# A change to a kernel

A Trainium2 kernel in raw Bass. Each change is traced through the code before it is run; then its result is given, and at the end why.

## The inputs

From the reference program:

~~~python
D_MODEL = 1024
BATCH = 1
SEQ = 512
DEPTH = 2
CTX_LEN = 256
GRID_W = 64
MIX_W = D_MODEL
N_GROUPS = 4
GROUP_W = MIX_W // N_GROUPS
IN_W = 8 * GROUP_W
NA_HEADS = 4
NA_HEAD_DIM = GROUP_W // NA_HEADS
NA_ROWS = 8
NA_COLS = 16
CONV_K = 3
FOURIER_HEADS = 4
FOURIER_DIM = GROUP_W // FOURIER_HEADS
S5_CH = 16
S5_GROUPS = GROUP_W // S5_CH
S5_STATE = 64
PEER_HEADS = 8
PEER_KEYS = 128
PEER_EXPERTS = PEER_KEYS * PEER_KEYS
PEER_TOPK = 16
PEER_QDIM = 256
PEER_HALF = PEER_QDIM // 2
PEER_CHUNK = 128
N_MOD = 6
EPS = 1e-6
NEG = -1e30
kernel_name = "hybrid_natten_conv_fnet_s5_peer_dit"
_drawn_inputs = setup_inputs
def setup_inputs(seed: int = 0) -> dict:
    key = jax.random.key(seed)
    ks = iter(jax.random.split(key, 40))
    f32 = jnp.float32
    def nrm(shape, s):
        return jax.random.normal(next(ks), shape, f32) * s
    D = D_MODEL
    n_idx = jnp.arange(S5_STATE, dtype=f32)
    return {
        "x": nrm((BATCH, SEQ, D), 1.0),
        "c": nrm((BATCH, D), 1.0),
        "ctx": nrm((BATCH, CTX_LEN, D), 1.0),
        "c_ctx": nrm((D,), 1.0),
        "ada_w": nrm((DEPTH, D, N_MOD * D), 0.5 * D ** -0.5),
        "ada_b": nrm((DEPTH, N_MOD * D), 0.02),
        "norm1_g": 1.0 + nrm((DEPTH, D), 0.02),
        "norm2_g": 1.0 + nrm((DEPTH, D), 0.02),
        "w_in": nrm((DEPTH, D, IN_W), D ** -0.5),
        "na_rpb": nrm((DEPTH, NA_HEADS, 2 * NA_ROWS - 1, 2 * NA_COLS - 1), 0.02),
        "conv_w": nrm((DEPTH, CONV_K, GROUP_W), CONV_K ** -0.5),
        "s5_a_re": -0.5 + nrm((DEPTH, 2, S5_GROUPS, S5_STATE), 0.01),
        "s5_a_im": math.pi * n_idx + nrm((DEPTH, 2, S5_GROUPS, S5_STATE), 0.01),
        "s5_b_re": nrm((DEPTH, 2, S5_GROUPS, S5_STATE, S5_CH), (2.0 * S5_CH) ** -0.5),
        "s5_b_im": nrm((DEPTH, 2, S5_GROUPS, S5_STATE, S5_CH), (2.0 * S5_CH) ** -0.5),
        "s5_c_re": nrm((DEPTH, 2, S5_GROUPS, S5_CH, S5_STATE), (2.0 * S5_STATE) ** -0.5),
        "s5_c_im": nrm((DEPTH, 2, S5_GROUPS, S5_CH, S5_STATE), (2.0 * S5_STATE) ** -0.5),
        "s5_log_dt": jax.random.uniform(next(ks), (DEPTH, 2, S5_GROUPS), f32,
                                        minval=math.log(1e-3), maxval=math.log(1e-1)),
        "s5_d": nrm((DEPTH, GROUP_W), 1.0),
        "s5_w_glu": nrm((DEPTH, GROUP_W, GROUP_W), GROUP_W ** -0.5),
        "grp_g": 1.0 + nrm((DEPTH, N_GROUPS, GROUP_W), 0.02),
        "w_out": nrm((DEPTH, MIX_W, D), MIX_W ** -0.5),
        "peer_wq": nrm((DEPTH, D, PEER_HEADS * PEER_QDIM), D ** -0.5),
        "peer_keys": nrm((DEPTH, PEER_HEADS, 2, PEER_KEYS, PEER_HALF), PEER_HALF ** -0.5),
        "peer_u": nrm((DEPTH, PEER_EXPERTS, D), D ** -0.5),
        "peer_v": nrm((DEPTH, PEER_EXPERTS, D), 1.0),
        "final_g": 1.0 + nrm((D,), 0.02),
    }
def setup_inputs(seed=0):
    import zlib
    import numpy as np
    out = dict(_drawn_inputs(seed))
    spreads = {}
    factors = {}
    for name, (base, spread) in spreads.items():
        noise = np.random.default_rng([zlib.crc32(name.encode()), seed]).standard_normal(out[name].shape)
        drawn = base * np.exp(spread * noise) if base else spread * noise
        out[name] = __import__('jax').numpy.asarray(drawn.astype(out[name].dtype))
    for name, factor in factors.items():
        out[name] = (out[name] * factor).astype(out[name].dtype)
    return out
~~~

## The kernel

This version passes the check below. Parts that the changes do not touch are left out, as marked.

~~~python
import math
from contextlib import ExitStack
import numpy as np
import concourse.bass as bass
from concourse import mybir
F32 = mybir.dt.float32
U32 = mybir.dt.uint32
ALU = mybir.AluOpType
ACT = mybir.ActivationFunctionType
AX = mybir.AxisListType
P = 128
D = 1024
KC = D // P
SEQ, CTX = 512, 256
TOK = SEQ + CTX
NT, NTL = TOK // P, SEQ // P
# ... lines 17 to 19 left out
NH, DH = 4, 64
GRID_W, ROWS = 64, SEQ // 64
# ... lines 22 to 25 left out
PH, PK, TOPK = 8, 128, 16
HALVES = 2 * PH
# ... lines 28 to 32 left out
        self.sem, self.n = sem, 0
    def on(self, ins, by=1):
        ins.then_inc(self.sem, by)
        self.n += by
        return self.n
def done(eng, signal, ins):
    eng.wait_ge(signal.sem, signal.on(ins))
class Machine:
    def __init__(self, nc, ctx):
# ... lines 42 to 45 left out
        self.x = ctx.enter_context(nc.sbuf_tensor("x_stream", [P, NT, D], F32))
        self.ident = ctx.enter_context(nc.sbuf_tensor("ident", [P, P], F32))
# ... lines 48 to 50 left out
        self.gate2 = ctx.enter_context(nc.sbuf_tensor("gate2_rows", [P, 2, D], F32))
        self.h = ctx.enter_context(nc.sbuf_tensor("h_tok", [P, NT, D], F32))
# ... lines 53 to 55 left out
        self.big = ctx.enter_context(nc.sbuf_tensor("big", [P, HALVES * TOK], F32))
        self.bank = [ctx.enter_context(nc.psum_tensor(f"bank{i}", [P, 512], F32)) for i in range(8)]
    def part(self, first, pattern, **sizes):
# ... lines 59 to 61 left out
class Stage:
    def __init__(self, m, last=False):
        self.m, self.nc, self.stack, self.last = m, m.nc, ExitStack(), last
# ... lines 65 to 69 left out
    def sem(self, name):
        sem = self.stack.enter_context(self.nc.semaphore(name))
        self.m.spent.append(sem.num)
        return Signal(sem)
    def sb(self, name, shape, dtype=F32):
        return self.stack.enter_context(self.nc.sbuf_tensor(f"{name}_{self.m.stages}", shape, dtype))
    def block(self):
        return self.stack.enter_context(self.nc.Block(no_gpsimd_drain=not self.last))
def bcast(ap, shape):
    return ap.broadcast_to(shape)
# ... lines 80 to 85 left out
def stage_load(m, a):
    nc = m.nc
    with Stage(m) as s:
        loads, c_in, c_out = s.sem("loads_done"), s.sem("cond_loaded"), s.sem("silu_done")
# ... lines 90 to 92 left out
        def _(sp):
            c_in.on(sp.dma_start(raw[:, :, :], a["cond"]), 16)
            loads.on(sp.dma_start(m.x[:, :NTL, :], a["x"].rearrange("(t p) d -> p t d", p=P)), 16)
            loads.on(sp.dma_start(m.x[:, NTL:, :], a["ctx"].rearrange("(t p) d -> p t d", p=P)), 16)
            loads.on(sp.dma_start(m.ident[:, :], a["ident"]), 16)
            loads.on(sp.dma_start(m.pick[:, :, :], a["pick"]), 16)
            loads.on(sp.dma_start(m.iota[:, :], a["iota"]), 16)
            sp.wait_ge(loads.sem, loads.n)
# ... lines 101 to 104 left out
def stage_modulation(m, a, l, rows, ht):
    nc = m.nc
    NB = N_MOD * D // 512
    W = 3
    with Stage(m) as s:
        ring = m.part(0, "w k n", w=W, k=KC, n=512)
        mod = s.sb("mod", [2, N_MOD, D])
        bias = m.h[0:2, :, :]
# ... lines 113 to 118 left out
        biasv = bias[:, :, :].rearrange("a j d -> a (j d)")
# ... lines 120 to 122 left out
        def _(sp):
            for r in range(2):
                small.on(sp.dma_start(bias[r:r + 1, :, :].rearrange("a j d -> a (j d)"), a["ada_b"][l:l + 1, :]), 16)
# ... lines 126 to 135 left out
        def _(pe):
# ... lines 137 to 145 left out
            for st in range(2):
                for b in range(NB):
                    n = st * NB + b
                    if n >= 4:
                        pe.wait_ge(cp.sem, n - 3)
                    bc.on(nc.tensor.matmul(m.bank[4 + n % 4][:, :], m.pick[:, st, :], modv[:, 512 * b:512 * b + 512],
# ... lines 152 to 164 left out
        def _(act):
            for n in range(2 * NB):
                st, b = divmod(n, NB)
                act.wait_ge(bc.sem, n + 1)
                dst = rowv[:, st, 512 * b:512 * b + 512] if b < 10 else m.gate2[:, st, 512 * (b - 10):512 * (b - 9)]
                cp.on(nc.scalar.activation(dst, m.bank[4 + n % 4][:, :], ACT.Copy))
class Norm:
    def __init__(self, s, m, rows, sc, sh, ht, tiles, banks, junk=None):
        self.m, self.rows, self.sc, self.sh, self.ht, self.tiles, self.banks = m, rows, sc, sh, ht, tiles, banks
        self.junk, self.ssq = junk or s.sb("squares", [P, D]), s.sb("ssq", [P, NT])
        self.squared, self.mean, self.root, self.h_done, self.turned, self.copied, self.scaled = (
            s.sem(n) for n in ("squares_done", "mean_done", "root_done", "h_done", "h_transposed", "hT_copied", "h_scaled"))
    def scalar(self, act):
        m, n, ssq = self.m, len(self.tiles), self.ssq
        for t in self.tiles:
            done(act, self.squared, m.nc.scalar.activation(self.junk[:, :], m.x[:, t, :], ACT.Square,
                                                           accum_out=ssq[:, t:t + 1]))
        act.wait_ge(self.mean.sem, 2)
        self.root.on(m.nc.scalar.activation(ssq[:, :n], ssq[:, :n], ACT.Sqrt))
        for i, t in enumerate(self.tiles):
            for c in range(2):
                act.wait_ge(self.turned.sem, 2 * i + c + 1)
                bank = m.bank[self.banks[(2 * i + c) % len(self.banks)]]
                self.copied.on(m.nc.scalar.activation(self.ht[:, 4 * c:4 * c + 4, t * P:(t + 1) * P],
                                                      bank[:, :].rearrange("p (k n) -> p k n", k=4), ACT.Copy))
    def vector(self, dve):
        m, n, ssq, V = self.m, len(self.tiles), self.ssq, self.m.nc.vector
        dve.wait_ge(self.squared.sem, n)
        done(dve, self.mean, V.tensor_scalar(ssq[:, :n], ssq[:, :n], 1.0 / D, EPS, ALU.mult, ALU.add))
        self.mean.on(V.reciprocal(ssq[:, :n], ssq[:, :n]))
        dve.wait_ge(self.root.sem, 1)
        for t in self.tiles:
            st = t // NTL
            done(dve, self.scaled, V.scalar_tensor_tensor(out=m.h[:, t, :], in0=m.x[:, t, :], scalar=ssq[:, t:t + 1],
                                                          in1=self.rows[:, st, self.sc, :], op0=ALU.mult, op1=ALU.mult))
            self.h_done.on(V.tensor_tensor(m.h[:, t, :], m.h[:, t, :], self.rows[:, st, self.sh, :], ALU.add))
        dve.wait_ge(self.h_done.sem, n)
    def tensor(self, pe):
        m, banks = self.m, self.banks
        for i, t in enumerate(self.tiles):
            pe.wait_ge(self.h_done.sem, i + 1)
            for c in range(2):
                u = 2 * i + c
                if u >= len(banks):
                    pe.wait_ge(self.copied.sem, u - len(banks) + 1)
                for k in range(4):
                    last = m.nc.tensor.transpose(m.bank[banks[u % len(banks)]][:, k * P:(k + 1) * P],
                                                 m.h[:, t, (4 * c + k) * P:(4 * c + k + 1) * P], m.ident[:, :])
                self.turned.on(last)
        pe.wait_ge(self.copied.sem, 2 * len(self.tiles))
class Project:
    def __init__(self, s, m, w_view, groups, ht, places, banks):
        self.m, self.w, self.groups, self.ht, self.places, self.banks = m, w_view, groups, ht, places, banks
        self.loaded = [s.sem(f"w_loaded{j}") for j in range(len(places))]
        self.used, self.multiplied, self.copied = s.sem("w_used"), s.sem("product_done"), s.sem("product_copied")
        self.u_pe = self.u_act = 0
    def outs(self, g):
        _col, dst, feat, spans = self.groups[g]
        if feat:
            return [(dst[:, b, t0:t0 + n], b, t0, n) for b in range(2) for t0, n in spans]
        return [(dst[:, t, :], None, t * P, GW) for t in spans]
    def sync(self, sp):
        W = len(self.places)
        for g, (col, *_r) in enumerate(self.groups):
            if g >= W:
                sp.wait_ge(self.used.sem, g - W + 1)
            self.loaded[g % W].on(sp.dma_start(self.places[g % W], self.w[:, :, GW * col:GW * (col + 1)]), 16)
    def tensor_group(self, pe, g):
        nc, W, NB = self.m.nc, len(self.places), len(self.banks)
        w = self.places[g % W]
        pe.wait_ge(self.loaded[g % W].sem, 16 * (g // W + 1))
        for _dst, b, t0, n in self.outs(g):
            if self.u_pe >= NB:
                pe.wait_ge(self.copied.sem, self.u_pe - NB + 1)
            bank = self.m.bank[self.banks[self.u_pe % NB]]
            for k in range(KC):
                lhs, rhs = (self.ht[:, k, t0:t0 + P], w[:, k, :]) if b is None \
                    else (w[:, k, b * P:(b + 1) * P], self.ht[:, k, t0:t0 + n])
                last = nc.tensor.matmul(bank[:, :n], lhs, rhs, start=(k == 0), stop=(k == KC - 1))
            self.multiplied.on(last)
            self.u_pe += 1
        pe.wait_ge(self.multiplied.sem, self.u_pe)
        self.used.on(pe.nop())
    def scalar_group(self, act, g):
        for dst, _b, _t0, n in self.outs(g):
            act.wait_ge(self.multiplied.sem, self.u_act + 1)
            bank = self.m.bank[self.banks[self.u_act % len(self.banks)]]
            self.copied.on(self.m.nc.scalar.activation(dst, bank[:, :n], ACT.Copy))
            self.u_act += 1
def stage_inputs(m, a, l, rows, groups, w_view, ht, seeds, tmp, wide, lc, base):
    nc = m.nc
    with Stage(m) as s:
        norm = Norm(s, m, rows, SC1, SH1, ht, list(range(NT)), (0, 1, 2, 3))
        w = s.sb("w_ring", [P, 2, KC, GW])
        proj = Project(s, m, w_view, groups, ht, [w[:, j, :, :] for j in range(2)], (4, 5, 6, 7))
        s5 = S5Weights(s, m, a, l, seeds, tmp, wide, lc, base)
        block = s.block()
        @block.sync
        def _(sp):
            s5.sync(sp)
            proj.sync(sp)
        @block.scalar
        def _(act):
            norm.scalar(act)
            for g in range(len(groups)):
                proj.scalar_group(act, g)
        @block.vector
        def _(dve):
            norm.vector(dve)
            s5.vector(dve)
        @block.tensor
        def _(pe):
# ... lines 277 to 282 stand in the diff
    with Stage(m) as s:
        bias = s.sb("pos_bias", [P, NH, 16, GRID_W])
        falling = ht[:, 0:6, :].rearrange("p k t -> p (k t)")[:, 0:NH * 16 * GRID_W] \
# ... lines 286 to 303 stand in the diff
            loads.on(sp.dma_start(flip[:, :], a["flip"]), 16)
            for h in range(NH):
                for half in range(2):
                    src = bass.AP(tensor=a["rpb"].tensor,
                                  offset=((l * NH + h) * rows + 1 - half) * pad,
                                  ap=[[1, GRID_W], [pad, 16], [1, GRID_W]])
# ... lines 310 to 406 stand in the diff
    nc = m.nc
    with Stage(m) as s:
        z = s.sb("conv_z", [P, 2, TOK + 4])
        w = s.sb("conv_w", [P, 2, 3])
        loads, ch, fin = s.sem("conv_w_loaded"), s.sem("conv_chain"), s.sem("conv_done")
        tp, cp = s.sem("conv_transposed"), s.sem("conv_copied")
        spans = spans_of(tiles)
        block = s.block()
        @block.sync
        def _(sp):
            loads.on(sp.dma_start(w[:, :, :], a["conv_w"][l]), 16)
        @block.vector
        def _(dve):
            for n in range(2):
                ch.on(nc.vector.memset(z[:, n, :], 0.0))
            dve.wait_ge(ch.sem, ch.n)
            dve.wait_ge(loads.sem, 16)
            for f in range(2):
                for st, t0, n in spans:
                    z0 = t0 + 1 + 2 * st
                    t = slice(t0, t0 + n)
                    done(dve, ch, nc.vector.tensor_tensor(z[:, f, z0:z0 + n], cc[:, f, t], cx[:, f, t], ALU.mult))
                    done(dve, ch, nc.vector.tensor_scalar(cx[:, f, t], z[:, f, z0 - 1:z0 - 1 + n], w[:, f, 0:1], None, ALU.mult))
                    for j in (1, 2):
                        done(dve, ch, nc.vector.scalar_tensor_tensor(out=cx[:, f, t], in0=z[:, f, z0 - 1 + j:z0 - 1 + j + n],
                                                                     scalar=w[:, f, j:j + 1], in1=cx[:, f, t],
                                                                     op0=ALU.mult, op1=ALU.add))
                    fin.on(nc.vector.tensor_tensor(cx[:, f, t], cx[:, f, t], cb[:, f, t], ALU.mult))
        @block.tensor
        def _(pe):
            pe.wait_ge(fin.sem, 2 * len(spans))
            for i, t in enumerate(tiles):
                for f in range(2):
                    last = nc.tensor.transpose(m.bank[i][:, f * P:(f + 1) * P], cx[:, f, t * P:(t + 1) * P], m.ident[:, :])
                tp.on(last)
        @block.scalar
        def _(act):
            for i, t in enumerate(tiles):
                act.wait_ge(tp.sem, i + 1)
                cp.on(nc.scalar.activation(y[:, t, GW:2 * GW], m.bank[i][:, 0:GW], ACT.Copy))
def stage_fourier(m, a, fz, y, tiles):
    nc = m.nc
    with Stage(m) as s:
        tab = [s.sb("dft_lat", [P, NTL, 2, SEQ]), s.sb("dft_ctx", [P, NT - NTL, 2, CTX])]
        ch = s.sb("dft_channels", [P, 2, P])
        pf = s.sb("dft_positions", [P, 2, 2, TOK])
        loads, mm, cp, om, oc = (s.sem(n) for n in ("dft_loaded", "pos_mm", "pos_copied", "chan_mm", "four_copied"))
        spans = spans_of(tiles)
        block = s.block()
        first = [(st, t0, n, f, c) for st, t0, n in spans for f in range(2) for c in range(2)]
        @block.sync
        def _(sp):
            loads.on(sp.dma_start(ch[:, :, :], a["dft_chan"]), 16)
            loads.on(sp.dma_start(tab[0][:, :, :, :], a["dft_lat"]), 16)
            if len(spans) > 1:
                loads.on(sp.dma_start(tab[1][:, :, :, :], a["dft_ctx"]), 16)
        @block.tensor
        def _(pe):
            pe.wait_ge(loads.sem, loads.n)
            for i, (st, t0, n, f, c) in enumerate(first):
                if i >= 4:
                    pe.wait_ge(cp.sem, i - 3)
                for lt in range(n // P):
                    last = nc.tensor.matmul(m.bank[i % 4][:, :n], fz[:, t0 // P + lt, f * P:(f + 1) * P],
                                            tab[st][:, lt, c, :], start=(lt == 0), stop=(lt == n // P - 1))
                mm.on(last)
            pe.wait_ge(cp.sem, len(first))
            for i, t in enumerate(tiles):
                if i >= 4:
                    pe.wait_ge(oc.sem, i - 3)
                for f in range(2):
                    for c in range(2):
                        last = nc.tensor.matmul(m.bank[4 + i % 4][:, f * P:(f + 1) * P], pf[:, f, c, t * P:(t + 1) * P],
                                                ch[:, c, :], start=(c == 0), stop=(c == 1))
                om.on(last)
        @block.scalar
        def _(act):
            for i, (st, t0, n, f, c) in enumerate(first):
                act.wait_ge(mm.sem, i + 1)
                cp.on(nc.scalar.activation(pf[:, f, c, t0:t0 + n], m.bank[i % 4][:, :n], ACT.Copy))
            for i, t in enumerate(tiles):
                act.wait_ge(om.sem, i + 1)
                oc.on(nc.scalar.activation(y[:, t, 2 * GW:3 * GW], m.bank[4 + i % 4][:, 0:GW], ACT.Copy))
# ... lines 490 to 492 left out
class S5Weights:
    def __init__(self, s, m, a, l, seeds, tmp, wide, lc, base):
# ... lines 495 to 501 left out
        self.loads, self.chain, self.placed = s.sem("s5_loaded"), s.sem("s5_chain"), s.sem("s5_placed")
    def sync(self, sp):
        a, l = self.a, self.l
        self.loads.on(sp.dma_start(self.pr[:, :, :], a["s5_params"][l]), 16)
        self.loads.on(sp.dma_start(self.bw[:, :, :, :], a["s5_b"][l]), 16)
        self.loads.on(sp.dma_start(self.cw[:, :, :, :], a["s5_c"][l]), 16)
    def vector(self, dve):
        V = self.m.nc.vector
        ch, wd, loads, K = self.chain, self.placed, self.loads, 10
# ... lines 511 to 513 left out
        def tt(o, x, z, op):
            done(dve, ch, V.tensor_tensor(o, x, z, op))
        def ts(o, x, s1, op0, s2=None, op1=None):
            done(dve, ch, V.tensor_scalar(o, x, s1, s2, op0, op1) if op1 else V.tensor_scalar(o, x, s1, None, op0))
        def stt(o, x, c, z, op0, op1):
            done(dve, ch, V.scalar_tensor_tensor(out=o, in0=x, scalar=c, in1=z, op0=op0, op1=op1))
# ... lines 520 to 530 left out
        dve.wait_ge(loads.sem, loads.n)
# ... lines 532 to 537 left out
        done(dve, ch, V.reciprocal(dt, dt))
# ... lines 539 to 565 left out
        done(dve, ch, V.reciprocal(den, den))
# ... lines 567 to 574 left out
        wide_f = lambda f: bcast(f.unsqueeze(2), [P, UNITS, 16])
# ... lines 576 to 604 left out
        done(dve, ch, V.memset(base[:, 0, :, 0:1], 1.0))
        done(dve, ch, V.memset(base[:, 1, :, 0:1], 0.0))
        n, j = 1, 0
        while n < BASE:
            c0, s0 = base[:, 0, :, 0:n], base[:, 1, :, 0:n]
            E = [bcast(seeds[:, j, q, :].unsqueeze(2), [P, UNITS, n]) for q in range(2)]
# ... lines 611 to 616 left out
def stage_s5(m, a, l, u, y, tiles, seeds, radius, wide, lc, base, ht):
    nc = m.nc
    order = [d * 8 + 4 * f + j for f in range(2) for d in range(2) for j in range(4)]
    with Stage(m) as s:
        tab = ht[:, 0:4, :].rearrange("p (a c) t -> p a c t", a=2)
        bu = ht[:, 4:8, :].rearrange("p (a c) t -> p a c t", a=2)
        wr, g_, pr = (m.part(i, "q t", q=q, t=TOK) for i, q in ((0, 2), (2 * TOK, 2), (4 * TOK, 4)))
        yf = m.part(8 * TOK, "f t", f=2, t=TOK)
        gl, sg = (m.part(10 * TOK + i * 2 * GW, "f n", f=2, n=GW) for i in (0, 1))
# ... lines 626 to 628 left out
        loads, tp, lbc, tb, bm, be, ch, pd, ym, tch = (s.sem(n) for n in (
# ... lines 630 to 637 left out
        def _(sp):
            loads.on(sp.dma_start(dsk[:, :], a["s5_d"][l]), 16)
            loads.on(sp.dma_start(gl, a["s5_w_glu"][l].rearrange("(f p) n -> p f n", p=P)), 16)
        @block.gpsimd
        def _(pool):
            G = nc.gpsimd
            for i, un in enumerate(order):
# ... lines 645 to 648 left out
                done(pool, tch, G.tensor_copy(sn[:, 0:BASE], base[:, 1, un, :]))
                n, j = BASE, BASE.bit_length() - 1
                while n < TOK:
                    w = min(n, TOK - n)
                    E = [seeds[:, j, q, un:un + 1] for q in range(3)]
                    for out, a0, e0, a1, e1 in ((c, c, 0, sn, 2), (sn, c, 1, sn, 0)):
                        tch.on(G.tensor_scalar(tt_[:, 0, :w], a0[:, 0:w], E[e0], 1.0, ALU.mult, ALU.mult))
                        done(pool, tch, G.tensor_scalar(tt_[:, 1, :w], a1[:, 0:w], E[e1], 1.0, ALU.mult, ALU.mult))
                        last = G.tensor_tensor(out[:, n:n + w], tt_[:, 0, :w], tt_[:, 1, :w], ALU.add)
                        if n + w < TOK or out is c:
                            done(pool, tch, last)
# ... lines 660 to 662 left out
        def _(pe):
            for d in range(2):
                for f in range(2):
                    for c in range(2):
                        k = 4 * d + 2 * f + c
                        last = nc.tensor.transpose(m.bank[k // 4][:, (k % 4) * P:(k % 4 + 1) * P],
                                                   wide[:, d, f, c, :, :].rearrange("p j h -> p (j h)"), m.ident[:, :])
                tp.on(last)
            pe.wait_ge(lbc.sem, 2)
            def drives(i):
# ... lines 673 to 677 left out
                if d == 0:
                    cx_, lt = u[q, f, SEQ:TOK], u[q, f, 0:SEQ]
                else:
                    cx_ = bass.AP(tensor=u.tensor, offset=u[q, f, TOK - 1:TOK].offset, ap=[u[q, f, 0:1].ap[0], [-1, CTX]])
                    lt = bass.AP(tensor=u.tensor, offset=u[q, f, SEQ - 1:SEQ].offset, ap=[u[q, f, 0:1].ap[0], [-1, SEQ]])
                D_ = drive[i % 2]
                for c in range(2):
                    lhs = lb[q, 4 * d + 2 * f + c, :]
                    nc.tensor.matmul(D_[2][:, c * CTX:(c + 1) * CTX], lhs, cx_, start=True, stop=True)
                    last = nc.tensor.matmul(D_[c][:, :], lhs, lt, start=True, stop=True)
                bm.on(last)
            def readout(i):
# ... lines 690 to 692 left out
                lat, cx_ = ((CTX, 0), (0, SEQ))[d]
                if i == 8:
                    pe.wait_ge(sk.sem, 2)
                for q in range(4):
# ... lines 697 to 699 left out
                    nc.tensor.matmul(read_lat[o, :], lhs, pr[:, q, lat:lat + SEQ], start=first, stop=last_)
                    last = nc.tensor.matmul(read_ctx[o, 0:CTX], lhs, pr[:, q, cx_:cx_ + CTX], start=first, stop=last_)
# ... lines 702 to 708 left out
            pe.wait_ge(loads.sem, loads.n)
            for i, t in enumerate(tiles):
# ... lines 711 to 716 left out
                for f in range(2):
                    last = nc.tensor.transpose(m.bank[2 + i % 2][:, f * P:(f + 1) * P], pr[:, f, t * P:(t + 1) * P],
                                               m.ident[:, :])
                gt.on(last)
        @block.scalar
        def _(act):
            for k in range(2):
                act.wait_ge(tp.sem, k + 1)
                lbc.on(act.activation(lb[:, 4 * k:4 * k + 4, :], m.bank[k][:, :].rearrange("p (b n) -> p b n", b=4), ACT.Copy))
            for i in range(UNITS):
# ... lines 727 to 729 left out
                for c in range(2):
                    act.activation(bu[:, i % 2, c, 0:CTX], drive[i % 2][2][:, c * CTX:(c + 1) * CTX], ACT.Copy)
                    last = act.activation(bu[:, i % 2, c, CTX:TOK], drive[i % 2][c][:, :], ACT.Copy)
# ... lines 733 to 737 left out
            for i, t in enumerate(tiles):
# ... lines 739 to 743 left out
        def _(dve):
            V = nc.vector
            dve.wait_ge(loads.sem, loads.n)
            for i, un in enumerate(order):
# ... lines 748 to 756 left out
                done(dve, ch, V.tensor_tensor(g_[:, 1, :], b[:, 0, :], sn, ALU.mult))
                ch.on(V.tensor_tensor(wr[:, 0, :], wr[:, 0, :], g_[:, 0, :], ALU.add))
                done(dve, ch, V.tensor_tensor(wr[:, 1, :], wr[:, 1, :], g_[:, 1, :], ALU.subtract))
                r = bcast(radius[:, un:un + 1], [P, TOK])
# ... lines 761 to 766 left out
                out = [pr[:, q, :] if un < 8 else reversed_columns(pr, q, TOK) for q in range(4)]
# ... lines 768 to 771 left out
                if i in (7, 15):
                    f = i // 8
                    dve.wait_ge(ym.sem, i + 1)
                    sk.on(V.scalar_tensor_tensor(out=yf[:, f, 0:SEQ], in0=u[:, f, 0:SEQ], scalar=dsk[:, f:f + 1],
                                                 in1=read_lat[:, :], op0=ALU.mult, op1=ALU.add))
                    sk.on(V.scalar_tensor_tensor(out=yf[:, f, SEQ:TOK], in0=u[:, f, SEQ:TOK], scalar=dsk[:, f:f + 1],
                                                 in1=read_ctx[:, 0:CTX], op0=ALU.mult, op1=ALU.add))
            for i, t in enumerate(tiles):
# ... lines 780 to 782 left out
def stage_merge(m, a, l, rows, y, yt, tiles):
    nc = m.nc
    n = len(tiles)
    with Stage(m) as s:
        w = m.part(0, "k d", k=KC, d=D)
        gg = s.sb("group_gains", [P, D])
        junk, ssq = s.sb("g_squares", [P, GW]), s.sb("g_ssq", [P, NT, 4])
        prod = s.sb("gated", [P, D])
        w_in, g_in = s.sem("w_out_loaded"), s.sem("gains_loaded")
        sq, ms, rt, yn, tp, ev, mm, add = (s.sem(x) for x in ("g_squares_done", "g_mean", "g_root", "y_normed",
# ... lines 793 to 799 left out
        def _(act):
            for t in tiles:
                for g in range(4):
                    done(act, sq, nc.scalar.activation(junk[:, :], y[:, t, g * GW:(g + 1) * GW], ACT.Square,
                                                       accum_out=ssq[:, t, g:g + 1]))
            act.wait_ge(ms.sem, 2)
            rt.on(nc.scalar.activation(ssq[:, :n, :], ssq[:, :n, :], ACT.Sqrt))
            for i, t in enumerate(tiles):
                for c in range(2):
                    act.wait_ge(tp.sem, 2 * i + c + 1)
                    ev.on(nc.scalar.activation(yt[:, 4 * c:4 * c + 4, t * P:(t + 1) * P],
                                               m.bank[(2 * i + c) % 4][:, :].rearrange("p (k n) -> p k n", k=4),
                                               ACT.Copy))
        @block.vector
        def _(dve):
            V = nc.vector
            dve.wait_ge(sq.sem, 4 * n)
            done(dve, ms, V.tensor_scalar(ssq[:, :n, :], ssq[:, :n, :], 1.0 / GW, EPS, ALU.mult, ALU.add))
            ms.on(V.reciprocal(ssq[:, :n, :], ssq[:, :n, :]))
# ... lines 819 to 825 left out
            for i, t in enumerate(tiles):
                for c in range(2):
                    dve.wait_ge(mm.sem, 2 * i + c + 1)
                    cols = slice(512 * c, 512 * c + 512)
                    done(dve, add, V.tensor_tensor(prod[:, cols], m.bank[4 + (2 * i + c) % 4][:, :],
                                                   rows[:, t // NTL, G1, cols], ALU.mult))
                    add.on(V.tensor_tensor(m.x[:, t, cols], m.x[:, t, cols], prod[:, cols], ALU.add))
        @block.tensor
        def _(pe):
            for i, t in enumerate(tiles):
                pe.wait_ge(yn.sem, 4 * (i + 1))
                for c in range(2):
# ... lines 838 to 840 left out
                    for k in range(4):
                        last = nc.tensor.transpose(m.bank[u % 4][:, k * P:(k + 1) * P],
                                                   y[:, t, (4 * c + k) * P:(4 * c + k + 1) * P], m.ident[:, :])
                    tp.on(last)
            pe.wait_ge(w_in.sem, 16)
            for i, t in enumerate(tiles):
# ... lines 847 to 857 left out
def stage_peer(m, a, l, rows, ht, w_view, tiles):
    nc = m.nc
    uv = a[f"peer_uv{l}"]
    with Stage(m) as s:
        ring = m.ring[:, :].rearrange("p (r d) -> p r d", r=RING)
        qt = m.part(0, "b t", b=HALVES, t=TOK)
        prod = s.sb("gated_experts", [P, D])
        norm = Norm(s, m, rows, SC2, SH2, ht, tiles, (0, 1, 2, 3), junk=prod)
        spans = [(0, SEQ), (SEQ, CTX)][:1 if len(tiles) <= NTL else 2]
        proj = Project(s, m, w_view, [(h, qt[:, 2 * h:2 * h + 2, :], True, spans) for h in range(PH)], ht,
                       [rows[:, st, SH1:SC1 + 1, :].rearrange("p j (k n) -> p (j k) n", n=GW) for st in range(2)],
                       (4, 5, 6, 7))
        keys = s.sb("keys_T", [P, HALVES, PK])
# ... lines 871 to 890 left out
        gathered, before = m.gathered, m.gathered[0].n
        ready, dots, gel, dg, used = (s.sem(x) for x in ("idx_ready", "dots_done", "gelu_done", "diag_done", "pair_used"))
        ch, issued, begun, acc_free = s.sem("topk_chain"), s.sem("pairs_begun"), s.sem("topk_begun"), s.sem("acc_free")
        qc, sc, tk = s.sem("q_staged"), s.sem("scores_done"), s.sem("scores_read")
        ex, exi = s.sem("gates_exp"), s.sem("gates_shifted")
# ... lines 896 to 907 left out
        def topk_half(dve, t, h, z):
            c = chain(dve)
            if z == 0:
                dve.wait_ge(sc.sem, t * PH + (h + 1))
# ... lines 912 to 921 left out
        def topk_cross(dve, t, h):
            c = chain(dve)
            c(V.tensor_tensor(cand[:, :].rearrange("p (i j) -> p i j", i=TOPK),
                              bcast(best[:, 0, :].unsqueeze(2), [P, TOPK, TOPK]),
                              bcast(best[:, 1, :].unsqueeze(1), [P, TOPK, TOPK]), ALU.add))
# ... lines 927 to 932 left out
        def topk_index(dve, t, h):
# ... lines 934 to 937 left out
            for z in range(2):
                c(V.tensor_tensor(hot[:, z, :, :], bcast(splitf[:, z, :].unsqueeze(2), [P, TOPK, TOPK]),
                                  bcast(m.iota[:, :].unsqueeze(1), [P, TOPK, TOPK]), ALU.is_equal))
                c(V.tensor_tensor(hot[:, z, :, :], hot[:, z, :, :],
                                  bcast(bif[:, z, :].unsqueeze(1), [P, TOPK, TOPK]), ALU.mult))
                c(V.tensor_reduce(out=half[:, z, :], in_=hot[:, z, :, :], axis=AX.X, op=ALU.add))
            c(V.scalar_tensor_tensor(out=idx_next[:, h * TOPK:(h + 1) * TOPK], in0=half[:, 0, :], scalar=float(PK),
                                     in1=half[:, 1, :], op0=ALU.mult, op1=ALU.add))
        def topk_part(dve, t, part):
            h, k = divmod(part, 4)
# ... lines 948 to 953 left out
        def gates_shift(dve, t):
            exi.on(V.tensor_tensor(gate_next[:, :, :], top[:, :, :], bcast(top[:, :, 0:1], [P, PH, TOPK]),
                                   ALU.subtract))
        def gates_norm(dve, t):
            c = chain(dve)
            dve.wait_ge(ex.sem, t + 1)
            c(V.tensor_reduce(out=red[:, :, 0:1], in_=gate_next[:, :, :], axis=AX.X, op=ALU.add))
            c(V.reciprocal(red[:, :, 1:2], red[:, :, 0:1]))
            c(V.tensor_tensor(gate_next[:, :, :], gate_next[:, :, :], bcast(red[:, :, 1:2], [P, PH, TOPK]), ALU.mult))
        HALF = SLOTS // 2
        def publish(eng, part):
            c = slice(part * HALF, (part + 1) * HALF)
            ready.on(V.tensor_copy(idx[:, c], idx_next[:, c]))
        def pool_tile(pool, t):
            for p in range(PAIRS):
# ... lines 969 to 972 left out
                for j in range(2):
                    sl = 2 * p + j
                    nc.gpsimd.indirect_dma_start(ring[:, sl % RING, :], None, uv,
                                                 bass.IndirectOffsetOnAxis(ap=idx[:, sl:sl + 1], axis=0)) \
                      .then_inc(gathered[sl % RING].sem, 16)
        def vector_tile(dve, t, stream, with_next):
# ... lines 979 to 982 left out
            def spread(p):
                dve.wait_ge(gel.sem, t * PAIRS + (p + 1))
                dve.wait_ge(used.sem, t * PAIRS + (PRIME + p - 1))
                for j in range(2):
                    last = V.tensor_scalar(diag[:, p % 2, j, :], m.ident[:, :], act_[:, p % 2, j:j + 1],
                                           gate[:, 2 * p + j:2 * p + j + 1], ALU.mult, ALU.mult)
                dg.on(last)
            for p in range(PAIRS):
                dve.wait_ge(dots.sem, t * PAIRS + (p + 1))
                for j in range(2):
                    sl = 2 * p + j
                    dve.wait_ge(gathered[sl % RING].sem, t * (16 * SLOTS // RING) + (before + 16 * (sl // RING + 1)))
                    last = V.tensor_tensor_reduce(out=junk[:, j, :], in0=ring[:, sl % RING, 0:D], in1=hcur[:, :], scale=1.0,
                                                  scalar=0.0, op0=ALU.mult, op1=ALU.add, accum_out=dot[:, p % 2, j:j + 1])
# ... lines 997 to 1015 left out
        def stage_scores_act(act, t, h):
            act.wait_ge(tk.sem, t * PH + (h + 1))
            qc.on(nc.scalar.activation(qs[:, h % 2, :, :], qt[:, 2 * h:2 * h + 2, bass.ds(t * P, P)], ACT.Copy))
# ... lines 1019 to 1026 left out
        def exp_gates(act, t):
            act.wait_ge(exi.sem, t + 1)
            ex.on(nc.scalar.activation(gate_next[:, :, :], gate_next[:, :, :], ACT.Exp))
        def scores(pe, t, h):
            pe.wait_ge(qc.sem, t * PH + (h + 1))
            for z in range(2):
                last = nc.tensor.matmul(m.bank[2 + h % 2][:, z * PK:(z + 1) * PK], qs[:, h % 2, z, :],
                                        keys[:, 2 * h + z, :], start=True, stop=True)
            sc.on(last)
        def tensor_tile(pe, t, with_next):
            for p in range(PAIRS):
                if with_next and p % 4 == 0 and p < 4 * PH:
                    scores(pe, t + 1, p // 4)
# ... lines 1040 to 1048 left out
        turn = min(n - 1, NTL)
        def every_tile(eng, body):
            with eng.Fori(0, turn) as t:
                body(t, 0, True)
            for t in range(turn, n):
                body(t, t // NTL, t + 1 < n)
        @block.sync
        def _(sp):
            sp.dma_start(keys[:, :, :], a["peer_keys"][l]).then_inc(k_in.sem, 16)
            proj.sync(sp)
        @block.gpsimd
        def _(pool):
            every_tile(pool, lambda t, st, nxt: pool_tile(pool, t))
# ... lines 1062 to 1064 left out
        def _(dve):
# ... lines 1066 to 1069 left out
            for part in range(4 * PH):
                topk_part(dve, 0, part)
# ... lines 1072 to 1074 left out
            every_tile(dve, lambda t, st, nxt: vector_tile(dve, t, st, nxt))
        @block.scalar
        def _(act):
# ... lines 1078 to 1083 left out
            every_tile(act, lambda t, st, nxt: scalar_tile(act, t, nxt))
        @block.tensor
        def _(pe):
            norm.tensor(pe)
            for h in range(PH):
# ... lines 1089 to 1091 left out
                scores(pe, 0, h)
            pe.sem_inc(used.sem, PRIME)
            every_tile(pe, lambda t, st, nxt: tensor_tile(pe, t, nxt))
def stage_final(m, a, out):
    nc = m.nc
    with Stage(m, last=True) as s:
        fg, junk, ssq = s.sb("final_gain", [P, D]), s.sb("f_squares", [P, D]), s.sb("f_ssq", [P, NTL])
        g_in, sq, ms, rt, fo, st = (s.sem(x) for x in ("final_gain_loaded", "f_squares_done", "f_mean", "f_root",
# ... lines 1100 to 1102 left out
        def _(sp):
            sp.dma_start(fg[:, :], a["final_g"].broadcast_to([P, D])).then_inc(g_in.sem, 16)
            for t in range(NTL):
                sp.wait_ge(fo.sem, t + 1)
                sp.dma_start(out[t * P:(t + 1) * P, :], m.h[:, t, :]).then_inc(st.sem, 16)
            sp.wait_ge(st.sem, 16 * NTL)
        @block.scalar
        def _(act):
            for t in range(NTL):
                done(act, sq, nc.scalar.activation(junk[:, :], m.x[:, t, :], ACT.Square, accum_out=ssq[:, t:t + 1]))
# ... lines 1113 to 1115 left out
        def _(dve):
            dve.wait_ge(sq.sem, NTL)
            done(dve, ms, nc.vector.tensor_scalar(ssq[:, :], ssq[:, :], 1.0 / D, EPS, ALU.mult, ALU.add))
            ms.on(nc.vector.reciprocal(ssq[:, :], ssq[:, :]))
            dve.wait_ge(rt.sem, 1)
            dve.wait_ge(g_in.sem, 16)
            for t in range(NTL):
                fo.on(nc.vector.scalar_tensor_tensor(out=m.h[:, t, :], in0=m.x[:, t, :], scalar=ssq[:, t:t + 1],
                                                     in1=fg[:, :], op0=ALU.mult, op1=ALU.mult))
def build(nc, a, out, until=None):
# ... lines 1126 to 1130 left out
    with ExitStack() as ctx:
        m = Machine(nc, ctx)
        go(stage_load, m, a)
        every = list(range(NT))
        spans = [(0, SEQ), (SEQ, CTX)]
        for l in range(DEPTH):
            tiles = every if l < DEPTH - 1 else every[:NTL]
            out_spans = spans[:2 if l < DEPTH - 1 else 1]
            view = lambda w: w[l].rearrange("(k p) n -> p k n", p=P)
            ht = m.ring[:, 0:KC * TOK].rearrange("p (k t) -> p k t", k=KC)
            rows = m.ring[:, KC * TOK:].rearrange("p (s j d) -> p s j d", s=2, j=N_MOD - 1)
# ... lines 1142 to 1145 left out
            q, k, cb, cc, cx, su = (m.part(i * 2 * TOK, "f t", f=2, t=TOK) for i in (0, 1, 2, 3, 4, 7))
            v, fz = (m.part(i * 2 * TOK, "t n", t=NT, n=GW) for i in (5, 6))
# ... lines 1148 to 1162 left out
def constants():
    i = np.arange(TOPK)
    col = np.arange(GRID_W)
    start = np.clip(col - 8, 0, GRID_W - 16)
    ok = (col[None, :] >= start[:, None]) & (col[None, :] < start[:, None] + 16)
    mask = np.where(ok, 0.0, -1e30).astype(np.float32)
    def dft(n, scale):
        w = 2 * np.pi * (np.outer(np.arange(n), np.arange(n)) % n) / n
        return np.cos(w) * scale, np.sin(w) * scale
    def positions(n):
        t = np.stack(dft(n, 1 / math.sqrt(n * DH)), 1).astype(np.float32)
        return np.ascontiguousarray(t.reshape(n // P, P, 2, n).transpose(1, 0, 2, 3))
    chan = np.zeros((P, 2, P), np.float32)
    c, sn = dft(DH, 1.0)
    for b in range(2):
        r = slice(b * DH, (b + 1) * DH)
# ... lines 1179 to 1182 left out
    for b in range(2):
        turn[b * GRID_W:(b + 1) * GRID_W, b * GRID_W:(b + 1) * GRID_W] = np.eye(GRID_W)[::-1]
    return {
        "ident": np.eye(P, dtype=np.float32), "pick": pick, "flip": turn,
        "iota": np.tile(i.astype(np.float32), (P, 1)),
        "col_mask": np.concatenate([mask, mask]),
        "dft_lat": positions(SEQ), "dft_ctx": positions(CTX), "dft_chan": chan,
    }
def layouts(x, c, ctx, c_ctx, ada_w, ada_b, norm1_g, norm2_g, w_in, na_rpb, conv_w, s5_a_re, s5_a_im, s5_b_re,
# ... lines 1192 to 1197 left out
    log_dt = np.repeat(s5_log_dt[..., None], DH, axis=-1)
    rpb = np.zeros((L, NH, 17, 2 * GRID_W - 1), np.float32)
    rpb[:, :, 1:16, 48:79] = na_rpb
    return {
# ... lines 1202 to 1211 left out
        **{f"peer_uv{l}": np.concatenate([peer_u[l], peer_v[l]], axis=-1) for l in range(L)},
        "final_g": final_g[None, :],
    }
def kernel(**inputs):
# ... lines 1216 to 1222 left out
    out = nc.dram_tensor("out", (SEQ, D), F32, kind="ExternalOutput").ap()
    build(nc, aps, out)
    r = run_bass_kernel_spmd(nc, [{f"in_{n}": v for n, v in arrays.items()}], core_ids=[0])
    return r.results[0]["out"].reshape(1, SEQ, D)
~~~

## The check

Each version is built for the chip and then run in the instruction-level simulator with its race detector on. The run must end, and the outputs must be finite and agree with the reference within bounds. A version can fail by a data race, a semaphore race, a deadlock, NaN or inf, wrong values, a read of memory that it has not written, or a refusal by the build. The simulator fills memory that was never written with NaN and refuses most reads of bytes that still belong to an earlier tile. The race detector takes semaphore waits and drains, with what follows from them, as order. Queue order serves between TensorE's matmuls and transposes, except in the row-tile case below; on another engine it does not order a compute instruction's write after an earlier compute instruction's read, whatever the distance. It also counts as data races, when nothing orders them, two engines on one PSUM bank and 32-partition quadrant, reads included; two matmuls from different row tiles of one tiling mode into one bank and quadrant; and two Pool instructions in which different Q7 cores both read or both write the same 16 partitions, the cores being counted from each operand's start partition. A wait on an engine's compute instruction covers its earlier compute instructions. Most reads of SBUF or PSUM bytes last written under another tensor's name are refused, padding included.

## Change 1, to the kernel above

~~~diff
--- before.py
+++ after.py
@@ -277,6 +277,7 @@
             norm.tensor(pe)
             for g in range(len(groups)):
                 proj.tensor_group(pe, g)
+SCORE_BUFS = 3
 def stage_attention(m, a, l, qt, kt, v, y, tiles, ht):
     nc = m.nc
     scale = DH ** -0.5
@@ -286,18 +287,28 @@
             .rearrange("p (h j c) -> p h j c", h=NH, j=16)
         flip = s.sb("flip", [P, P])
         mask = s.sb("col_mask", [P, GRID_W])
-        sc = s.sb("scores", [P, 2, TOK])
+        sc = s.sb("scores", [P, SCORE_BUFS, TOK])
         pt = s.sb("probs_T", [P, 2, TOK])
-        st = s.sb("softmax_stats", [P, 2, 4])
+        st = s.sb("softmax_stats", [P, 4, 4])
         loads, biased, turned = s.sem("bias_loaded"), s.sem("bias_masked"), s.sem("bias_turned")
         sm, tp, om = s.sem("scores_mm"), s.sem("probs_transposed"), s.sem("out_mm")
-        sb_, mx, od = s.sem("scores_biased"), s.sem("max_done"), s.sem("out_done")
+        sb_, mx, rc, od = s.sem("scores_biased"), s.sem("max_done"), s.sem("sum_inverted"), s.sem("out_done")
         ex, pc = s.sem("exp_done"), s.sem("probsT_copied")
-        todo = [(t, h) for t in tiles for h in range(NH)]
+        context = [(t, h) for t in tiles[NTL:] for h in range(NH)]
+        todo = context + [(t, h) for t in tiles[:NTL] for h in range(NH)]
+        n_ctx, N = len(context), len(todo)
         pad, rows = 2 * GRID_W - 1, 17
         block = s.block()
-        def keys(t):
-            return (0, TOK) if t < NTL else (SEQ, CTX)
+        def scores_lat(i):
+            return m.bank[i % SCORE_BUFS]
+        def scores_ctx(i):
+            return m.bank[3 + i % 2][:, CTX * (i // 2 % 2):CTX * (i // 2 % 2) + CTX]
+        def out_of(i):
+            return scores_ctx(i)[:, 0:DH]
+        def turned_lat(i):
+            return m.bank[5 + i % 2]
+        def turned_ctx(i):
+            return m.bank[7][:, CTX * (i % 2):CTX * (i % 2) + CTX]
         @block.sync
         def _(sp):
             loads.on(sp.dma_start(mask[:, :], a["col_mask"]), 16)
@@ -310,97 +321,119 @@
                     loads.on(sp.dma_start(falling[64 * half:64 * half + 64, h, :, :], src), 16)
         @block.vector
         def _(dve):
-            dve.wait_ge(loads.sem, loads.n)
-            for b in range(2 * NH):
-                h, j = b // 2, 8 * (b % 2)
-                dve.wait_ge(turned.sem, b + 1)
-                biased.on(nc.vector.tensor_tensor(bias[:, h, j:j + 8, :],
-                                                  m.bank[b][:, :].rearrange("p (j c) -> p j c", j=8),
-                                                  bcast(mask[:, :].unsqueeze(1), [P, 8, GRID_W]), ALU.add))
-            dve.wait_ge(biased.sem, 2 * NH)
+            def mask_bias():
+                dve.wait_ge(loads.sem, loads.n)
+                for b in range(2 * NH):
+                    h, j = b // 2, 8 * (b % 2)
+                    dve.wait_ge(turned.sem, b + 1)
+                    biased.on(nc.vector.tensor_tensor(bias[:, h, j:j + 8, :],
+                                                      turned_lat(b)[:, :].rearrange("p (j c) -> p j c", j=8),
+                                                      bcast(mask[:, :].unsqueeze(1), [P, 8, GRID_W]), ALU.add))
+                dve.wait_ge(biased.sem, 2 * NH)
             def finish(i):
                 t, h = todo[i]
+                dve.wait_ge(ex.sem, i + 1)
+                rc.on(nc.vector.reciprocal(st[:, i % 4, 2:3], st[:, i % 4, 1:2]))
                 dve.wait_ge(om.sem, i + 1)
-                done(dve, od, nc.vector.reciprocal(st[:, i % 2, 2:3], st[:, i % 2, 1:2]))
-                od.on(nc.vector.tensor_scalar(y[:, t, h * DH:(h + 1) * DH], m.bank[6 + i % 2][:, 0:DH],
-                                              st[:, i % 2, 2:3], None, ALU.mult))
+                dve.wait_ge(rc.sem, rc.n)
+                od.on(nc.vector.tensor_scalar(y[:, t, h * DH:(h + 1) * DH], out_of(i), st[:, i % 4, 2:3], None,
+                                              ALU.mult))
             for i, (t, h) in enumerate(todo):
+                if i == n_ctx:
+                    mask_bias()
                 dve.wait_ge(sm.sem, i + 1)
-                if i >= 2:
-                    finish(i - 2)
-                k0, n = keys(t)
+                if i >= SCORE_BUFS:
+                    dve.wait_ge(tp.sem, i - SCORE_BUFS + 1)
+                k = i % SCORE_BUFS
                 if t < NTL:
                     j0 = 7 - 2 * t
                     sb_.on(nc.vector.scalar_tensor_tensor(
-                        out=sc[:, i % 2, 0:SEQ], in0=m.bank[i % 2][:, :], scalar=scale,
-                        in1=bias[:, h, :, :].rearrange("p j c -> p (j c)")[:, (j0) * GRID_W:(j0 + 8) * GRID_W],
+                        out=sc[:, k, 0:SEQ], in0=scores_lat(i)[:, :], scalar=scale,
+                        in1=bias[:, h, :, :].rearrange("p j c -> p (j c)")[:, j0 * GRID_W:(j0 + 8) * GRID_W],
                         op0=ALU.mult, op1=ALU.add))
-                sb_.on(nc.vector.tensor_scalar(sc[:, i % 2, SEQ:TOK], m.bank[2 + i % 2][:, 0:CTX], scale, None, ALU.mult))
+                sb_.on(nc.vector.tensor_scalar(sc[:, k, SEQ:TOK], scores_ctx(i), scale, None, ALU.mult))
                 dve.wait_ge(sb_.sem, sb_.n)
-                mx.on(nc.vector.tensor_reduce(out=st[:, i % 2, 0:1], in_=sc[:, i % 2, k0:TOK], axis=AX.X,
-                                              op=ALU.max, negate=True))
-            for i in (len(todo) - 2, len(todo) - 1):
+                if i >= 4:
+                    dve.wait_ge(od.sem, i - 3)
+                mx.on(nc.vector.tensor_reduce(out=st[:, i % 4, 0:1], in_=sc[:, k, (0 if t < NTL else SEQ):TOK],
+                                              axis=AX.X, op=ALU.max, negate=True))
+                if i >= 2:
+                    finish(i - 2)
+            for i in range(N - 2, N):
                 finish(i)
         @block.scalar
         def _(act):
             def copy_t(i):
                 t, _h = todo[i]
                 act.wait_ge(tp.sem, i + 1)
+                if i >= 2:
+                    act.wait_ge(om.sem, i - 1)
                 if t < NTL:
-                    nc.scalar.activation(pt[:, i % 2, 0:SEQ], m.bank[4][:, :], ACT.Copy)
-                pc.on(nc.scalar.activation(pt[:, i % 2, SEQ:TOK], m.bank[5][:, 0:CTX], ACT.Copy))
+                    nc.scalar.activation(pt[:, i % 2, 0:SEQ], turned_lat(i)[:, :], ACT.Copy)
+                pc.on(nc.scalar.activation(pt[:, i % 2, SEQ:TOK], turned_ctx(i), ACT.Copy))
             for i, (t, h) in enumerate(todo):
-                k0, n = keys(t)
+                if i >= 2:
+                    copy_t(i - 2)
+                k0 = 0 if t < NTL else SEQ
                 act.wait_ge(mx.sem, i + 1)
-                if i >= 2:
-                    act.wait_ge(od.sem, 2 * (i - 1))
-                ex.on(nc.scalar.activation(sc[:, i % 2, k0:TOK], sc[:, i % 2, k0:TOK], ACT.Exp,
-                                           bias=st[:, i % 2, 0:1], accum_out=st[:, i % 2, 1:2]))
-                if i >= 1:
-                    copy_t(i - 1)
-            copy_t(len(todo) - 1)
+                ex.on(nc.scalar.activation(sc[:, i % SCORE_BUFS, k0:TOK], sc[:, i % SCORE_BUFS, k0:TOK], ACT.Exp,
+                                           bias=st[:, i % 4, 0:1], accum_out=st[:, i % 4, 1:2]))
+            copy_t(N - 2)
+            copy_t(N - 1)
         @block.tensor
         def _(pe):
+            def turn_bias():
+                pe.wait_ge(loads.sem, loads.n)
+                for b in range(2 * NH):
+                    h, j = b // 2, 8 * (b % 2)
+                    if b >= 2:
+                        pe.wait_ge(biased.sem, b - 1)
+                    turned.on(nc.tensor.matmul(turned_lat(b)[:, :], flip[:, :],
+                                               falling[:, h, j:j + 8, :].rearrange("p j c -> p (j c)"),
+                                               start=True, stop=True))
+                pe.wait_ge(biased.sem, 2 * NH)
             def scores(i):
                 t, h = todo[i]
                 r = slice(DH * (h % 2), DH * (h % 2) + DH)
-                if i >= 2:
-                    pe.wait_ge(mx.sem, i - 1)
+                if i >= SCORE_BUFS:
+                    pe.wait_ge(mx.sem, i - SCORE_BUFS + 1)
+                if i >= 4:
+                    pe.wait_ge(od.sem, i - 3)
                 q = qt[r, h // 2, t * P:(t + 1) * P]
                 if t < NTL:
-                    nc.tensor.matmul(m.bank[i % 2][:, :], q, kt[r, h // 2, 0:SEQ], start=True, stop=True)
-                sm.on(nc.tensor.matmul(m.bank[2 + i % 2][:, 0:CTX], q, kt[r, h // 2, SEQ:TOK], start=True, stop=True))
+                    nc.tensor.matmul(scores_lat(i)[:, :], q, kt[r, h // 2, 0:SEQ], start=True, stop=True)
+                sm.on(nc.tensor.matmul(scores_ctx(i), q, kt[r, h // 2, SEQ:TOK], start=True, stop=True))
+            def transpose(i):
+                t, _h = todo[i]
+                pe.wait_ge(ex.sem, i + 1)
+                if i >= 2:
+                    pe.wait_ge(pc.sem, i - 1)
+                for n in range(0 if t < NTL else NTL, NT):
+                    dst = turned_lat(i)[:, n * P:(n + 1) * P] if n < NTL \
+                        else turned_ctx(i)[:, (n - NTL) * P:(n - NTL + 1) * P]
+                    last = nc.tensor.transpose(dst, sc[:, i % SCORE_BUFS, n * P:(n + 1) * P], m.ident[:, :])
+                tp.on(last)
             def weighted(i):
                 t, h = todo[i]
                 tiles_k = range(NT) if t < NTL else range(NTL, NT)
                 pe.wait_ge(pc.sem, i + 1)
-                if i >= 2:
-                    pe.wait_ge(od.sem, 2 * (i - 1))
                 for n, kt_ in enumerate(tiles_k):
-                    last = nc.tensor.matmul(m.bank[6 + i % 2][:, 0:DH], pt[:, i % 2, kt_ * P:(kt_ + 1) * P],
+                    last = nc.tensor.matmul(out_of(i), pt[:, i % 2, kt_ * P:(kt_ + 1) * P],
                                             v[:, kt_, h * DH:(h + 1) * DH], start=(n == 0), stop=(n == len(tiles_k) - 1))
                 om.on(last)
-            pe.wait_ge(loads.sem, loads.n)
-            for b in range(2 * NH):
-                h, j = b // 2, 8 * (b % 2)
-                turned.on(nc.tensor.matmul(m.bank[b][:, :], flip[:, :],
-                                           falling[:, h, j:j + 8, :].rearrange("p j c -> p (j c)"),
-                                           start=True, stop=True))
-            pe.wait_ge(biased.sem, 2 * NH)
+            if not n_ctx:
+                turn_bias()
             scores(0)
-            for i, (t, h) in enumerate(todo):
-                if i + 1 < len(todo):
-                    scores(i + 1)
-                pe.wait_ge(ex.sem, i + 1)
-                if i >= 1:
-                    pe.wait_ge(pc.sem, i)
-                for kt_ in range(0 if t < NTL else NTL, NT):
-                    dst = m.bank[4][:, kt_ * P:(kt_ + 1) * P] if kt_ < NTL else m.bank[5][:, (kt_ - NTL) * P:(kt_ - NTL + 1) * P]
-                    last = nc.tensor.transpose(dst, sc[:, i % 2, kt_ * P:(kt_ + 1) * P], m.ident[:, :])
-                tp.on(last)
+            scores(1)
+            for i in range(N):
+                if i + 2 < N:
+                    scores(i + 2)
                 if i >= 1:
                     weighted(i - 1)
-            weighted(len(todo) - 1)
+                transpose(i)
+                if i == n_ctx - 3:
+                    turn_bias()
+            weighted(N - 1)
 def spans_of(tiles):
     return [(0, 0, SEQ)] + ([(1, SEQ, CTX)] if len(tiles) > NTL else [])
 def stage_conv(m, a, l, cb, cc, cx, y, tiles):
~~~

### Trace

1. The hunks, in order.
- `SCORE_BUFS = 3` is a new constant.
- `sc` goes to 3 slots, `st` to 4. `rc` is a new semaphore.
- `todo` puts context items first, with `n_ctx` and `N`.
- The bank helpers are `scores_lat` 0-2, `scores_ctx` 3-4 in halves, `out_of` in the first 64 columns of those halves, `turned_lat` 5-6, and `turned_ctx` bank 7 in halves.
- DVE: bias masking becomes `mask_bias()`, called at `i == n_ctx`. `finish` is reordered and uses `rc`. There are new waits on `tp` and `od`.
- ACT: `copy_t(i - 2)` comes before exp `i`, with a wait on `om`.
- PE: `turn_bias()`, `scores` two items ahead, `weighted(i - 1)` before `transpose(i)`, and `turn_bias()` after trip `n_ctx - 3`.

2. Sizes. Layer 0 has tiles 0..5, so `context` holds tiles 4 and 5 times 4 heads: `n_ctx` = 8, `N` = 24. Layer 1 has `n_ctx` = 0 and `N` = 16. `sc` grows by 768·4 = 3072 bytes per partition and `st` by 32. The full SBUF total cannot be formed from the printed lines, and the growth is small.

3. Slot reuse of `sc`. Item 3 writes slot 0 after `dve.wait_ge(tp.sem, i - SCORE_BUFS + 1)` = 1, so transpose 0 has read it. Exp 0 came before that transpose through `ex`. Item 23 waits `tp` 21, which is item 20 of the same slot. That wait closes the slot reuse.

4. Slot reuse of `st`. At item 4, DVE waits `od` >= 1. `od` rises once per `finish`, so item 0's inverse has been read, and exp 0 is covered through `ex`. The reciprocal in `finish(i)` follows `ex >= i + 1`. The scale follows `rc.n`, which is 1, 2, 3 and so on. No count disagrees.

5. Bank 7: does `transpose(1)` write its second half while ACT copies the first half of item 0? `weighted(0)` stands before it in trip 1 and waits `pc` >= 1, the mark on the last copy of item 0. A wait on an engine's compute instruction covers its earlier compute instructions, so the copy from bank 5 or 6 is also over. `weighted` therefore orders this pair, although `transpose`'s own `pc` wait is looser.

6. Banks 3 and 4: item `i` uses bank `3 + i % 2`, half `i // 2 % 2`. Item 0 is bank 3, columns 0:256. Item 1 is bank 4, 0:256. Item 2 is bank 3, 256:512. Item 3 is bank 4, 256:512. Items 0 and 2 share a bank on all 128 partitions. What holds PE's `scores(2)` behind DVE's read of item 0?

7. PE's first instructions in layer 0: `n_ctx` is 8, so `turn_bias` is skipped. Then come `scores(0)`, `scores(1)`, and in trip 0 `scores(2)`. Its waits are `if i >= SCORE_BUFS` (2 >= 3 is false) and `if i >= 4` (false). So it writes bank 3 with no wait. DVE's first trip passes `dve.wait_ge(sm.sem, i + 1)` = 1 and reads `scores_ctx(0)` in bank 3 with `tensor_scalar`. `sm` = 1 orders `scores(0)` before that read. Nothing orders the read against `scores(2)` in either direction. The Trainium skill's PSUM page states that two engines on one bank and quadrant collide even at disjoint columns, and the check counts this as a data race.

8. Middle trip, does a later wait close it? In PE trip 4, `scores(6)` waits `mx` >= 4 (items 0..3) and `od` >= 3 (items 0..2). Trip 3's `transpose(3)` waited `ex` >= 4. DVE's read of `scores_ctx(4)`, bank 3, is covered by `mx` >= 5 only, so `scores(6)` writing bank 3 is again unordered with it. Likewise `weighted(2)` in trip 3 writes bank 3 through `out_of(2)`, after `scores(4)` was issued in trip 2. It waits `pc` >= 3, which says nothing of DVE's read for item 4. The conflict recurs in steady state.

9. The other users of these banks. `finish(i - 2)` reads bank `3 + i % 2`. `scores(i + 2)` waits `od` >= i - 1, which covers that item, and the following `weighted(i)` inherits this. Between PE instructions, `start=True` clears the whole bank's bits, but each accumulation group runs unbroken on PE, so no partial sum is lost.

10. `turn_bias` in layer 0 is called after trip 5 (8 - 3). By then PE has issued `scores` 0..7, `weighted` 0..4 and `transpose` 0..5. Matmuls b = 0 and 1 go out, and b = 2 waits `biased` >= 1. Who raises `biased`? Only `mask_bias()`, at DVE trip 8. Can DVE get there?

11. DVE trip 7: `sm` >= 8 is met by `scores(7)`, `tp` >= 5 is met, and `od` >= 4 is met by `finish(3)` in trip 5. It emits `mx` 8 and then runs `finish(5)`, which waits `om` >= 6. `om` stands at 5, since `weighted(5)` is in PE trip 6, behind `turn_bias`. PE waits for `biased` from DVE and DVE waits for `om` from PE. This is a cycle on every schedule, so the run cannot end.

12. Layer 1: `turn_bias` runs before `scores(0)`, and `mask_bias` at DVE trip 0 matches it. The condition `i == n_ctx - 3` is -3 and never true. Banks 5 and 6 alternate with `biased` >= b - 1, so b = 2 waits for b = 0. That part holds, but layer 0 stops first.

13. Operand legality: each DVE instruction has at most one PSUM tensor input, and PSUM writes come from PE in F32. `pt` reuse is covered by `om` >= i - 1 in `copy_t(i)`. Nothing further arises.

14. Weighing. Two faults stand. The bank 3 conflict arises at items 0 and 2, with no ordering on any path, and a detector built on waits sees it at the first `scores(2)`. The PE-DVE cycle is equally firm but comes seven items later, after many such pairs. The forecast is a data race on PSUM bank 3 first. The deadlock at `turn_bias` is the alternative if the detector lets the bank pairs through.

Verdict before the run: it fails with a data race (chance of passing: 2 in 100).

### Result

The version failed with a data race.

~~~text
PsumBankConflict: PSUM bank conflict (core 0): DVE READ(bank3) and the earlier PE WRITE(bank3) both use PSUM bank 3, partitions 0-31, and nothing orders them: the earlier instruction is PE instruction #459 and engine DVE is only synchronized with PE instructions through #457.
Prior Instruction I-2054 :  PE Matmult out=[dt.float32@bank3_set+256:[[512, 128], [1, 256]]] in=[dt.float32@big_set+2816:[[12288, 64], [1, 256]], dt.float32@big_set+1280:[[12288, 64], [1, 128]]] start_tensor_calc=True stop_tensor_calc=True tile_size=(64, 128) tile_position=(0, 0)  update:S[scores_mm]++1
Current Instruction I-1624 : DVE TensorScalarPtr wait:S[scores_mm]>=1 out=[dt.float32@scores_4_set+512:[[2304, 128], [1, 256]]] in=[dt.float32@bank3_set:[[512, 128], [1, 256]], 0.125] op0=AluOpType.mult reverse0=False op1=AluOpType.bypass reverse1=False apply_transpose=False is_tensor_scalar_addr=False is_scalar_tensor_tensor=False is_tensor_tensor_scan=False negate_second_output=False  update:S[scores_biased]++1
  Fil
~~~

## Trying a fix

Step 7 found it: PE #459 is `scores(2)`, writing columns 256:512 of bank 3; DVE's `scores_ctx(0)` read covers PE only through #457, `scores(0)`. The patch also orders the `weighted` writes of step 8 and moves the `turn_bias` call of steps 10 and 11.

~~~diff
--- before.py
+++ after.py
@@ -396,6 +396,6 @@
                 t, h = todo[i]
                 r = slice(DH * (h % 2), DH * (h % 2) + DH)
-                if i >= SCORE_BUFS:
-                    pe.wait_ge(mx.sem, i - SCORE_BUFS + 1)
+                if i >= 2:
+                    pe.wait_ge(mx.sem, i - 1)
                 if i >= 4:
                     pe.wait_ge(od.sem, i - 3)
@@ -418,4 +418,7 @@
                 tiles_k = range(NT) if t < NTL else range(NTL, NT)
                 pe.wait_ge(pc.sem, i + 1)
+                pe.wait_ge(mx.sem, min(i + 3, N))
+                if i >= 2:
+                    pe.wait_ge(od.sem, i - 1)
                 for n, kt_ in enumerate(tiles_k):
                     last = nc.tensor.matmul(out_of(i), pt[:, i % 2, kt_ * P:(kt_ + 1) * P],
@@ -432,5 +435,5 @@
                     weighted(i - 1)
                 transpose(i)
-                if i == n_ctx - 3:
+                if i == n_ctx - 2:
                     turn_bias()
             weighted(N - 1)
~~~

`scores(i)` now follows DVE's read of item `i - 2`; `weighted(i)` follows that of `i + 2`, and `od` also covers the tail, where no further `scores` runs. The new risk is a cycle: `weighted(6)` waits for `mx` 9, behind `mask_bias`. After trip 6, `turn_bias` precedes it, while `weighted(5)` lets DVE finish trip 7. No SBUF or PSUM is added. Left-out lines leave a small doubt. Chance of passing: 90 in 100.

The patched version passed the check.

The run confirms the three hunks together (not run on a chip); none was tested alone. The patch cures the conflict with real order and keeps the layout. It gives up an overlap: `weighted(i)` now waits until DVE has read the scores of item `i + 2`. From i = 4 the new `mx` wait in `scores` repeats what `od` implies, and in `weighted` only the last item needs the `od` wait.

## Why change 1 failed

The check's own rule decides: an access to one column half of a PSUM bank needs an order against the other engine's access to the other half in the same 32-partition quadrant, and here both span all 128 partitions. The PSUM page of the Trainium skill agrees. Before the change, `if i >= 2: pe.wait_ge(mx.sem, i - 1)` held PE back in `scores`, and, once the bias was masked, the outputs had banks 6 and 7 to themselves.

A chip is exposed to harm: the PSUM page measured wrong data in colliding reads and status 1004 when the accesses overlap in time. This version on a chip: not run.

The trace in hindsight. The forecast was right, and step 7 decided it.

Step 8 is false in part: "covered by `mx` >= 5 only, so `scores(6)` writing bank 3 is again unordered". `scores(6)` waits `od` >= 3, raised by `finish(2)` in DVE trip 4, after that trip's read of `scores_ctx(4)`. That pair is ordered; the same holds for every `scores(i)` from i = 4. The other unguarded score write is `scores(3)`, whose `mx` >= 1 leaves item 1's read in bank 4 open. Step 8's second pair, `weighted(2)` against the read for item 4, is truly unordered.

Step 9 leaves out the tail. For its i = N - 2 and N - 1 there is no `scores(i + 2)`. `weighted(N - 2)` is still ordered, since its `pc` wait follows exp N - 1, which waited `mx` >= N, raised after `finish(N - 4)`. Nothing orders the write of `weighted(N - 1)` against `finish(N - 3)`, which reads the same bank.

The cycle of steps 10 and 11 recounts correctly, but the failing run stopped before it. The patched version lacks it: `turn_bias()` moves to `n_ctx - 2`, trip 6, after `weighted(5)`.

To carry over. When a change packs two items into halves of one PSUM bank and issues further ahead, check for each PE write, the first and last trips included, a wait that covers the other engine's last access to any column of that bank in the same 32-partition quadrant, and count waits on later semaphores such as `od` too.
